# A change to a kernel

A Trainium2 kernel in raw Bass. Each change is traced through the code before it is run; then its result is given, and at the end why.

## The inputs

From the reference program:

~~~python
D_MODEL = 1024
BATCH = 1
SEQ = 512
DEPTH = 2
GRID_W = 64
CTX_LEN = 256
N_EVEN = (DEPTH + 1) // 2
N_ODD = DEPTH // 2
N_MOD = 6
ATT_WIDTH = D_MODEL // 2
HY_WIDTH = D_MODEL - ATT_WIDTH
ATT_V_DIM = 128
ATT_HEADS = ATT_WIDTH // ATT_V_DIM
ATT_QK_DIM = ATT_V_DIM // 2
Q_COLS = ATT_HEADS * 2 * ATT_QK_DIM
K_COLS = ATT_HEADS * 2 * ATT_QK_DIM
V_COLS = ATT_HEADS * ATT_V_DIM
KV_START = Q_COLS
HY_START = Q_COLS + K_COLS + V_COLS
HY_COLS = 3 * HY_WIDTH
IN_COLS = HY_START + HY_COLS
Q_BLOCK = 128
ROPE_BASE = 10000.0
HY_POS_EMB = 33
HY_FILTER_HIDDEN = 64
HY_SHORT_CONV = 3
HY_DECAY_TARGET = 1e-2
HY_FAST_DECAY_PCT = 0.3
HY_SLOW_DECAY_PCT = 1.5
HY_FILTER_STD = 0.005
POOL_WINDOWS = (2, 4, 8, 16)
POOL_GROUPS = len(POOL_WINDOWS)
POOL_GROUP_DIM = D_MODEL // POOL_GROUPS
D_FF = 4 * D_MODEL
NORM_EPS = 1e-6
SUBLN_EPS = 1e-5
LRU_WIDTH = D_MODEL
LRU_BLOCKS = 8
LRU_BLOCK_W = LRU_WIDTH // LRU_BLOCKS
CONV_W = 4
LRU_C = 8.0
MLA_HEADS = 8
QK_NOPE = 128
QK_ROPE = 64
def setup_inputs(seed=0):
    out = dict(first_inputs(seed))
    for name, value in second_inputs(seed + 1).items():
        if name != "x":
            out[name + "_2"] = value
    return out
def setup_inputs(seed=0):
    import zlib
    import numpy as np
    out = dict(_drawn_inputs(seed))
    spreads = {}
    factors = {'norm1_g': 3.292,
     'mix_b_out': 6.543,
     'lam_q1': 7.462,
     'lam_k1': 3.005,
     'lam_q2': 8.0,
     'lam_k2': 6.724,
     'subln_g': 5.003,
     'hy_conv_b': 8.0,
     'hy_pos_b1': 8.0,
     'hy_freq1': 8.0,
     'hy_pos_b2': 7.807,
     'hy_freq2': 8.0,
     'pool_scale': 4.847,
     'conv_b_2': 4.994,
     'lru_ba_2': 47.095,
     'lru_bx_2': 21.934,
     'q_norm_g_2': 8.0,
     'kv_norm_g_2': 8.0,
     'final_norm_g_2': 26.456}
    for name, (base, spread) in spreads.items():
        noise = np.random.default_rng([zlib.crc32(name.encode()), seed]).standard_normal(out[name].shape)
        drawn = base * np.exp(spread * noise) if base else spread * noise
        out[name] = jnp.asarray(drawn.astype(out[name].dtype))
    for name, factor in factors.items():
        out[name] = (out[name] * factor).astype(out[name].dtype)
    return out
~~~

## The kernel

This version passes the check below. Parts that the changes do not touch are left out, as marked.

~~~python
import math
import numpy as np
import concourse.bass as bass
from concourse import mybir
D, T, C = 1024, 512, 256
P = 128
KD = D // P
FF = 4 * D
F2 = -(-8 * D // (3 * 256)) * 256
SLOT = 2048
RING = 3
ADA_COLS = 384
ADA_N = 6 * D // ADA_COLS
ADA_DEEP = 4
CTX_ADA_N = -(-2 * D // ADA_COLS)
# ... lines 16 to 59 left out
        self.cols = {}
def make_stages():
# ... lines 62 to 71 left out
    for (i, s), count in zip(((0, 0), (0, 1), (1, 0), (1, 1), (2, 0), (2, 1)) + tuple((3, s) for s in range(5)),
                             (1, 1, 1, 1, 4, 4, 2, 2, 2, 1, 1)):
# ... lines 74 to 78 left out
    for n, first in enumerate((5, 9, 18)):
# ... lines 80 to 86 left out
        for (st, s), (after, t) in zip(section, section[1:]):
            full = tuple(n for layer, c, n, half in st.ada.get(s, ()) if half)
            if full:
                after.cols[t] = full
        assert not halves and not section[-1][0].ada.get(section[-1][1])
# ... lines 92 to 97 left out
class Signal:
    def __init__(self, nc, ctx, name, step=1):
        self.sem = ctx.enter_context(nc.semaphore(name))
        self.step, self.raised, self.seen = step, 0, {}
    def next(self, me, n=1):
        self.seen[me.name] = self.seen.get(me.name, 0) + n
        return self.seen[me.name] * self.step
class Engine:
# ... lines 106 to 108 left out
    def count(self, ins, sig):
        sig.raised += 1
        self.last = (sig, sig.raised)
        return ins
    def own(self):
        sig, n = self.last
        return sig.sem, n * sig.step
def build(nc, a, out):
# ... lines 117 to 121 left out
    with ctx:
        base0 = (nc.sbuf_base + 31) // 32 * 32
        total = (nc.sbuf_bytes_remaining - 64) // 4
        ctx.enter_context(nc.sbuf_tensor("slab", [P, total], f32))
        cursor = [base0]
        def place(name, shape, dt=f32, at=None):
            size = 4 * int(np.prod(shape[1:]))
            where = cursor[0] if at is None else at
            if at is None:
                cursor[0] += (size + 31) // 32 * 32
# ... lines 132 to 138 stand in the diff
        raw_at = cursor[0]
        raw = place("w_raw", [P, RING, SLOT])
        wl = place("w_lo", [P, RING, SLOT], f32r, at=raw_at)
        wh = place("w_hi", [P, RING, SLOT], f32r)
        small_at = cursor[0]
        small = place("small", [P, 8, T])
        big_at = cursor[0]
        big = place("big", [P, 32, T])
        ada_at = cursor[0]
        ada_w = place("ada_w", [P, 2, 4 * ADA_COLS])
        extra = place("extra", [P, 6, T], at=ada_at)
        staging = place("staging", [P, 2, T])
        rstd = place("rstd", [P, T])
        sq = place("squares", [P, 2, T])
        t1 = place("t1", [P, T])
        ones = place("ones", [P, P])
        ident = place("ident", [P, P])
        causal = place("causal", [P, P])
        acc = place("ada_acc", [P, ADA_COLS])
        vec = place("vec", [P, VEC_N])
        mods = place("mods", [P, 2, 48])
        modc = place("mods_ctx", [P, 3 * CTX_ADA_N])
        sc = place("sig_c", [P, 16])
        sc2 = place("silu_c", [P, 8, 2])
        gain = place("gain", [P, 8])
        gainc = place("gain_ctx", [P, 8])
        decay4 = place("lru_decay", [P, 16])
        cols = place("cols", [P, 32])
        sp = place("softplus", [P, 3, 16])
        shift_acc = place("shift_acc", [P, 2 * P])
        shift_out = place("shift_out", [P, 2])
        warm = place("warm", [P, 1])
        eps12 = place("eps12", [P, 1])
        eps_ones = place("eps_ones", [P, P])
        hid_h = place("hidden_hi", [P, 16, T], f32r, at=big_at)
        hid_l = place("hidden_lo", [P, 16, T], f32r, at=big_at + 4 * 16 * T)
        ch = place("ctx_hi", [P, KD, C], f32r, at=small_at)
        cz = place("ctx_mod", [P, KD, C], at=small_at + 4 * KD * C)
        cl = place("ctx_lo", [P, KD, C], f32r, at=small_at + 4 * KD * C)
        lamp, eps6, eps5, lame, neglam, postg = (cols[:, 0:2], cols[:, 2:3], cols[:, 3:4], cols[:, 4:6],
                                                 cols[:, 6:7], cols[:, 7:8])
        fb = cols[:, 8:10]
        sums, rsum = cols[:, 16:20], cols[:, 20:24]
        negmax = cols[:, 12:16]
        rowmax = cols[:, 24:28]
        ps = ctx.enter_context(nc.psum_tensor("psum", [P, 8, T], f32))
        def B(i, n=T):
            return ps[:, i, 0:n]
# ... lines 187 to 189 left out
        def S(name, step=1):
            if name not in signals:
                signals[name] = Signal(nc, ctx, name, step)
            return signals[name]
        def L(name):
            return S(name, 16)
        w_loaded = [L("w_loaded%d" % r) for r in range(RING)]
# ... lines 197 to 199 left out
        def acc_of(n):
            return sq[:, 0, 0:ADA_COLS] if n < LATE_N and n % 2 else acc[:, :]
        def ada_place(n):
            return (0, CTX_ADA_N + n) if n < LATE_N else ((n - LATE_N) // ADA_N + 1, (n - LATE_N) % ADA_N)
        slot_done = S("slot_done")
        evacuated = S("evacuated")
# ... lines 206 to 211 stand in the diff
        ada_read, ada_stored = S("ada_read"), S("ada_stored")
        mixed, mlp1, mlp2 = stages[0:5], stages[5:9], stages[9:13]
        apart = (0, 1)
        hybrid = [stages[13:22], stages[22:31]]
        sites = [Site(n, *x) for n, x in enumerate((
            (mlp1[0], (0, 24), True), (mlp2[0], (1, 24), False),
# ... lines 218 to 225 left out
        def unscaled(site):
            return (alone_h, alone_l) if site.apart else (xh, xl)
# ... lines 228 to 237 left out
        exp_rows = (big[:, 30, :], big[:, 31, :], sq[:, 0, :])
# ... lines 239 to 251 left out
        def _(eng):
            me = engines["sync"]
            me.e = eng
            def load(dst, src, sig):
                me.count(eng.dma_start(dst, src).then_inc(L(sig).sem, 16), L(sig))
            def load_first_ada(n):
                b = n % ADA_DEEP
                if n >= ADA_DEEP:
                    eng.wait_ge(ada_cols.sem, n - ADA_DEEP + 1)
                for half in range(2):
                    eng.dma_start(first_w[:, b, half, :], a["ada0"][2 * n + half]).then_inc(first_loaded[b].sem, 16)
# ... lines 263 to 266 left out
            def load_slot(st, s):
# ... lines 268 to 270 left out
                eng.dma_start(raw[:, g % RING, 0:st.floats], a["w%d" % st.index][s]).then_inc(w_loaded[g % RING].sem, 16)
                if g >= 2:
                    before, b = slots[g - 2]
                    for layer, c, n, half in before.ada.get(b, []):
                        load_ada(layer, c, n, half)
            def load_stage(st, first=0):
# ... lines 277 to 288 stand in the diff
                load_first_ada(n)
            load_slot(mixed[0], 1)
# ... lines 291 to 297 stand in the diff
                load_stage(st)
            load_slot(mixed[4], 0)
            load_slot(mixed[4], 1)
            eng.wait_ge(S("head1").sem, HEADS1)
            load(big[:, 0:4, :], a["dft_cos"].rearrange("(k p) t -> p k t", p=P), "dft_loaded")
            load(big[:, 4:8, :], a["dft_sin"].rearrange("(k p) t -> p k t", p=P), "dft_loaded")
            load(small[0:33, 6, 0:64], a["pos_w1"], "filter_loaded")
            load(extra[0:33, 0, :], a["pos_z"], "filter_loaded")
            load(small[0:64, 6, 64:128], a["pos_w2"], "filter_loaded")
            load(small[0:64, 4:6, :], a["pos_w3"].rearrange("p (a n) -> p a n", a=2), "filter_loaded")
            load(small[:, 0:4, :], a["decay"].rearrange("(k p) t -> p k t", p=P), "filter_loaded")
            eng.wait_ge(S("taps").sem, 4)
            load(small[:, 4:8, :], a["dft_sin_back"].rearrange("(k p) t -> p k t", p=P), "dft_back_loaded")
# ... lines 311 to 315 left out
            load(small[:, 4, :].bitcast(i32), a["pos2"], "pos2_loaded")
# ... lines 317 to 321 left out
            load(big[:, 8:12, :], a["pool_inv"].rearrange("g p t -> p g t"), "pool_loaded")
            load(big[:, 12:16, :], a["pool_w"].rearrange("p (a n) -> p a n", a=4), "pool_loaded")
            for st in mlp2:
                load_stage(st, 2 if st is mlp2[0] else 0)
            for l in range(2):
# ... lines 327 to 329 left out
                load(small[:, 0:4, :], a["lru_w"][l].rearrange("p (a n) -> p a n", a=4), "lru_loaded")
# ... lines 331 to 334 left out
                for pair in range(HEADS2 // 2):
                    if pair:
                        eng.wait_ge(S("proj_out").sem, 9 * (4 * l + pair))
                    load(w_q, a["w_uq"][l, pair].rearrange("k p n -> p k n"), "proj_loaded")
                    load(w_k, a["w_ukv"][l, pair, :, 0:256], "proj_loaded")
                    load(w_v, a["w_ukv"][l, pair, :, 256:512], "proj_loaded")
# ... lines 341 to 345 left out
            for k in range(KD):
                eng.wait_ge(S("out_ready").sem, k + 1)
                load(out[k * P:(k + 1) * P, :], h[:, k, :], "stored")
            eng.wait_ge(L("stored").sem, 16 * (KD))
        @block.tensor
        def _(eng):
            me = engines["tensor"]
            me.e = eng
            mm = nc.tensor.matmul
# ... lines 355 to 362 left out
            def three(o, w_h, w_l, x_h, x_l, first, last):
                mm(o, w_h, x_h, start=first, stop=False)
                mm(o, w_h, x_l, start=False, stop=False)
                return mm(o, w_l, x_h, start=False, stop=last)
            def slot(st, s, x_h, x_l, wait_k=None, x_read=None):
# ... lines 368 to 372 left out
                if st.name == "v":
                    for o in range(KEYS1 // P):
                        dst = ps[:, 2 * r + (0, 1, 4)[o // 2], (o % 2) * 256:(o % 2) * 256 + 256]
# ... lines 376 to 380 left out
                else:
                    for k in range(st.kt):
                        if wait_k:
                            wait_k(k)
                        for m in range(st.mt):
# ... lines 386 to 388 left out
                            if st.name == "k":
                                ins = three(B(4 + 2 * r + m, C), wh[:, b, w], wl[:, b, w], ch[:, k, :], cl[:, k, :], *ends)
# ... lines 391 to 399 left out
                    ada_column(n)
            def ada_column(n):
                for j in range(3):
                    at = 3 * (n % 2) + j
                    ins = mm(ps[:, 7, at:at + 1], acc_of(n)[:, j * P:(j + 1) * P], ones[:, 0:1],
                             start=True, stop=True)
# ... lines 406 to 418 stand in the diff
                    mm(B(6), ones[:], t1[:], start=True, stop=False)
                    mm(B(6), eps_ones[:], first_sum, start=False, stop=True)
                    ins = mm(B(5), ones[:], first_sum, start=True, stop=True)
                else:
                    ins = mm(B(6), ones[:], t1[:], start=True, stop=True)
                me.count(ins.then_inc(S("ssq_ready").sem, 1), S("ssq_ready"))
            def shift_columns(site):
                eng.wait_ge(S("shift_summed").sem, site.index + 1)
                for o in range(2):
                    ins = mm(ps[:, 4, o:o + 1], shift_acc[:, o * P:(o + 1) * P], ones[:, 0:1], start=True, stop=True)
                ins.then_inc(S("shift_cols").sem, 1)
            def products(st, x_h, x_l, first_waits=True):
                site = site_of.get(st.slot0)
                for s in range(st.slots):
# ... lines 433 to 439 left out
                    else:
                        slot(st, s, x_h, x_l, next_k if s == bool(site) and first_waits else None)
                    ada_columns(st.cols.get(s, ()))
            def mlp(section):
                for n, st in enumerate(section):
                    if st.kt == KD:
# ... lines 446 to 466 stand in the diff
            products(mixed[3], xh, xl, False)
            def scores1(n):
                hd, q = steps1[n]
                for c in range(2):
                    eng.wait_ge(S("exp1").sem, max(0, 2 * (n - 1) + c + 1))
                    r = slice(64 * c, 64 * c + 64)
                    mm(ps[:, 2 * c, :], big[r, hd, q * P:(q + 1) * P], KT1[r, hd, 0:T], start=True, stop=True)
# ... lines 474 to 480 stand in the diff
                for j in range(KEYS1 // P):
                    ins = mm(B(6), big[:, 10 + j, hd * P:(hd + 1) * P], small[:, j, :], start=j == 0, stop=j == 5)
                me.count(ins.then_inc(S("values1").sem, 1), S("values1"))
            def osum1():
                eng.wait_ge(S("osq1").sem, S("osq1").next(me))
                me.count(mm(B(7), ones[:], sq[:, 0, :], start=True, stop=True).then_inc(S("osum1").sem, 1), S("osum1"))
            scores1(0)
            for n, (hd, q) in enumerate(steps1):
# ... lines 489 to 496 left out
                for j in range(KEYS1 // P):
                    ins = nc.tensor.transpose(ps[:, 4 + j // 4, (j % 4) * P:(j % 4 + 1) * P],
                                              rows1(n)[:, j * P:(j + 1) * P], ident[:])
# ... lines 500 to 502 left out
            eng.wait_ge(L("filter_loaded").sem, L("filter_loaded").next(me, 5))
            eng.wait_ge(S("head1").sem, HEADS1)
            me.count(mm(ps[0:64, 0, :], small[0:33, 6, 0:64], extra[0:33, 0, :], start=True, stop=True).then_inc(S("pos_out").sem, 1), S("pos_out"))
            eng.wait_ge(S("sines").sem, S("sines").next(me))
            me.count(mm(ps[0:64, 1, :], small[0:64, 6, 64:128], extra[0:64, 1, :], start=True, stop=True).then_inc(S("pos_out").sem, 1), S("pos_out"))
            eng.wait_ge(S("sines").sem, S("sines").next(me))
            for t in range(4):
                eng.wait_ge(S("taps_used").sem, max(0, t - 1))
                for half in range(2):
                    ins = mm(B(2 + 2 * (t % 2) + half), extra[0:64, 2, t * P:(t + 1) * P], small[0:64, 4 + half, :],
                             start=True, stop=True)
                me.count(ins.then_inc(S("taps").sem, 1), S("taps"))
            for j in range(4):
                eng.wait_ge(S("u_turned").sem, max(0, j - 1))
                for t in range(4):
                    ins = nc.tensor.transpose(ps[:, 6 + j % 2, t * P:(t + 1) * P], big[:, 20 + j, t * P:(t + 1) * P], ident[:])
                me.count(ins.then_inc(S("u_turns").sem, 1), S("u_turns"))
            eng.wait_ge(L("dft_loaded").sem, L("dft_loaded").next(me, 2))
            eng.wait_ge(S("taps_used").sem, 4)
            eng.wait_ge(S("u_turned").sem, 4)
            for t in range(4):
                ins = mm(ps[0:1, 6, :], big[:, 4 + t, 0:1], big[:, 8 + t, :], start=t == 0, stop=t == 3)
            me.count(ins.then_inc(S("nyquist").sem, 1), S("nyquist"))
            for n in range(16):
                which, part, f = n // 8, n // 4 % 2, n % 4
                eng.wait_ge(S("spectrum_out").sem, max(0, n - 3))
                for t in range(4):
                    src = small[:, t, :] if which else big[:, 8 + 4 * part + t, :]
                    ins = mm(B(n % 4), big[:, 4 * part + t, f * P:(f + 1) * P], src, start=t == 0, stop=t == 3)
                me.count(ins.then_inc(S("spectrum").sem, 1), S("spectrum"))
            eng.wait_ge(L("dft_back_loaded").sem, L("dft_back_loaded").next(me))
# ... lines 534 to 543 left out
            eng.wait_ge(L("pool_loaded").sem, L("pool_loaded").next(me, 2))
            for n in range(KD):
# ... lines 546 to 548 left out
                for k in range(2):
                    at = (2 * g + k) * 256 + m * P
# ... lines 551 to 554 left out
            for l in range(2):
                products(hybrid[l][0], xh, xl)
                eng.wait_ge(L("lru_loaded").sem, L("lru_loaded").next(me))
                gates = [(st, s) for st in hybrid[l][1:4] for s in range(st.slots)]
                for n, (st, s) in enumerate(gates):
                    if n < KD:
# ... lines 561 to 565 left out
                        mm(B(bank + 1), LRU_W[:, 8 + t, :], big[:, t, :], start=True, stop=True).then_inc(S("gates_out").sem, 1)
                    if n == KD:
# ... lines 568 to 570 left out
                        mm(B(5), ones[:], latent2, start=True, stop=True).then_inc(S("latents_summed").sem, 1)
# ... lines 572 to 574 left out
                def proj2(pair, o):
                    if o == 0:
                        eng.wait_ge(L("proj_loaded").sem, L("proj_loaded").next(me, 3))
# ... lines 578 to 590 left out
                def scores2(i):
# ... lines 592 to 599 left out
                    mm(dst, qk[hd][:, q * P:keys], qk[3 + hd][:, 0:keys], start=True, stop=False)
                    mm(dst, qk[2][rows, q * P:keys], big[rows, 27, 0:keys], start=False, stop=True).then_inc(S("scores2").sem, 1)
                def values2(hd):
# ... lines 603 to 607 left out
                    for j in range(4):
                        ins = mm(ps[:, 7, j * P:T], v2[:, j, hd % 2 * P:(hd % 2 + 1) * P], extra[:, j, j * P:T],
# ... lines 610 to 616 left out
                for i in range(steps2):
# ... lines 618 to 620 left out
                    if pair + 1 < HEADS2 // 2:
                        for o in ahead.get(i % 8, ()):
# ... lines 623 to 628 left out
                    for j in range(q + 1):
                        ins = nc.tensor.transpose(ps[:, 5 + n % 2, j * P:(j + 1) * P],
                                                  exp_rows[n % 3][:, j * P:(j + 1) * P], ident[:])
                    ins.then_inc(S("turns2").sem, 1)
                values2(HEADS2 - 1)
                products(hybrid[l][4], xh, xl)
                mlp(hybrid[l][5:])
            row_sums()
        @block.scalar
        def _(eng):
            me = engines["scalar"]
# ... lines 640 to 656 stand in the diff
                eng.wait_ge(*me.own())
            def norm_his(outs, tiles):
                for o, x in zip(outs, tiles):
                    eng.wait_ge(S("y_ready").sem, S("y_ready").next(me))
                    me.count(act(o, x, ACT.Copy).then_inc(S("hi_ready").sem, 1), S("hi_ready"))
                    eng.wait_ge(*me.own())
            def ready_root():
                act(warm[:], eps12[:], ACT.Sqrt)
            def tile_part(m, site=None):
                before = sum_added.seen.get("scalar", 0)
                if site is merged:
                    if m:
                        eng.wait_ge(sum_added.sem, before + 2 * m - 2)
                    act(sq[:, 0, :] if m else first_sum, h[:, m, :], ACT.Square)
                    act(sq[:, 1, :] if m else t1[:], h[:, m, :], ACT.Square,
                        scale=V("final_g", m)).then_inc(part_squared.sem, 1)
                else:
                    if m >= 3:
                        eng.wait_ge(sum_added.sem, before + m - 2)
                    act(sq[:, m % 2, :] if m else t1[:], h[:, m, :], ACT.Square).then_inc(part_squared.sem, 1)
# ... lines 677 to 680 left out
            def root(site=None):
                eng.wait_ge(S("root_used").sem, S("root_ready").raised)
                eng.wait_ge(S("ssq_ready").sem, S("ssq_ready").next(me))
# ... lines 684 to 687 left out
            def scaled_his(site):
# ... lines 689 to 691 left out
                for k in range(KD):
# ... lines 693 to 699 left out
                    me.count(act(xh[:, k, :], sq[:, k % 2, :], ACT.Identity, bias=shift[:, k:k + 1]).then_inc(S("hi_ready").sem, 1), S("hi_ready"))
# ... lines 701 to 724 left out
            def lru_in(s, o, r, dst):
                if s == 0:
                    return act(dst, sq[:, o, :], ACT.Identity, bias=shift_out[:, o:o + 1])
                return act(dst, B(2 * r + o), ACT.Copy)
            def angle_sine(st, s):
                if st is mlp1[1] and s in (2, 4):
                    eng.wait_ge(S("angles2").sem, S("angles2").next(me))
                    at = small[:, 5 if s == 2 else 6, :]
                    me.count(act(at, at, ACT.Sin).then_inc(S("sines2").sem, 1), S("sines2"))
            def mlp(section, site=None):
                for st in section:
                    if st is section[-1]:
                        ready_root()
                    for s in range(st.slots):
# ... lines 739 to 744 left out
                        elif st.name == "up":
                            if g not in site_of:
                                eng.wait_ge(slot_done.sem, g + 1)
                            for o in range(2):
                                q = st.staged0 + 2 * s + o
                                eng.wait_ge(staging_used.sem, q - 1)
                                if g in site_of:
                                    ins = act(staging[:, q % 2, :], sq[:, o, :], ACT.Relu, bias=shift_out[:, o:o + 1])
# ... lines 753 to 756 left out
                                act(hid_h[:, 2 * s + o, :], staging[:, q % 2, :], ACT.Square).then_inc(hid_hi_ready.sem, 1)
                        elif st.name == "gateup":
                            if g in site_of:
                                ins = act(staging[:, s % 2, :], sq[:, 0, :], ACT.Silu, bias=shift_out[:, 0:1])
# ... lines 761 to 766 left out
            eng.wait_ge(L("vec_loaded").sem, L("vec_loaded").next(me))
            act(sc[:, 0:8], V("c", 0, 8), ACT.Sigmoid)
            me.count(act(sc[:, 8:16], V("c_ctx", 0, 8), ACT.Sigmoid).then_inc(S("sig_c").sem, 1), S("sig_c"))
            eng.wait_ge(*me.own())
            eng.wait_ge(S("consts_ready").sem, S("consts_ready").next(me))
            eng.wait_ge(S("sp_abs").sem, S("sp_abs").next(me))
            me.count(act(sp[:, 0, :], sp[:, 1, :], ACT.Exp, scale=-1.0).then_inc(S("sp_exp").sem, 1), S("sp_exp"))
            eng.wait_ge(*me.own())
            eng.wait_ge(S("lam_sums").sem, S("lam_sums").next(me))
            me.count(act(lame, ps[:, 0, 0:2], ACT.Exp).then_inc(S("lam_exp").sem, 1), S("lam_exp"))
            eng.wait_ge(*me.own())
            ctx_in = big[:, 0:4, :].rearrange("p a (b t) -> p (a b) t", t=C)
            norm_root([h[:, k, :] for k in range(KD)], T, D, eps6, {0: "x_loaded0", 4: "x_loaded1"})
            norm_root([ctx_in[:, k, :] for k in range(KD)], C, D, eps6, {0: "ctx_loaded"})
            split_hi(0)
            norm_his([xh[:, k, :] for k in range(KD)], [xz[:, k, :] for k in range(KD)])
            split_hi(1)
            norm_his([ch[:, k, :] for k in range(KD)], [cz[:, k, :] for k in range(KD)])
            ident_f = ACT.Identity
            stage(mixed[0], lambda s, o, r, dst: act(dst, B(2 * r + o), ident_f, bias=V("mix_b_in", 2 * s + o)))
            stage(mixed[1], lambda s, o, r, dst: act(
                dst[:, 0:T if o < 2 else C], B(2 * r + o) if o < 2 else B(4 + 2 * r + o - 2, C), ident_f,
                bias=V("mix_b_in", 4 + 2 * s + o % 2)))
            stage(mixed[2], lambda s, o, r, dst: act(
                dst[:, 0:256], ps[:, 2 * r + (0, 1, 4)[o // 2], (o % 2) * 256:(o % 2) * 256 + 256], ACT.Copy))
            stage(mixed[3], lambda s, o, r, dst: act(dst, B(2 * r + o), ident_f, bias=V("mix_b_in", 12 + 2 * s + o)))
            def exps1(n):
                for c in range(2):
# ... lines 795 to 801 left out
                    me.count(act(dst, ps[:, 2 * c:2 * c + 2, :].rearrange("p a t -> p (a t)")[:, 0:KEYS1],
                                         ACT.Exp, bias=negmax[:, 2 * (n % 2) + c:2 * (n % 2) + c + 1], scale=64 ** -0.5,
                                         accum_out=sums[:, 2 * (n % 2) + c:2 * (n % 2) + c + 1]).then_inc(S("exp1").sem, 1), S("exp1"))
                    eng.wait_ge(*me.own())
            def osq1(hd):
                eng.wait_ge(S("values1").sem, hd + 1)
                me.count(act(sq[:, 0, :], B(6), ACT.Square).then_inc(S("osq1").sem, 1), S("osq1"))
# ... lines 809 to 815 left out
            for n, (hd, q) in enumerate(steps1):
# ... lines 817 to 821 left out
                me.count(act(small[:, 0:6, q * P:(q + 1) * P],
                                        ps[:, 4:6, :].rearrange("p a t -> p (a t)")[:, 0:KEYS1].rearrange("p (j t) -> p j t", t=P),
# ... lines 824 to 842 left out
            me.count(act(sq[0:1, 0, :], ps[0:1, 6, :], ACT.Copy, scale=V("dft_scale", p=1)).then_inc(S("nyquist_read").sem, 1), S("nyquist_read"))
# ... lines 844 to 871 left out
            for l in range(2):
# ... lines 873 to 889 left out
                def latent_squares():
# ... lines 891 to 893 left out
                    act(latent2, big[:, 26, :], ACT.Square).then_inc(S("latents_squared").sem, 1)
# ... lines 895 to 926 left out
                def exps2(n):
# ... lines 928 to 931 left out
                    act(exp_rows[c][:, 0:keys], B(2 + c, keys), ACT.Exp, bias=negmax[:, c:c + 1], scale=192 ** -0.5,
# ... lines 933 to 937 left out
                for i in range(steps2):
                    n, pair, q = n0 + i, i // 8, i % 4
                    if pair + 1 < HEADS2 // 2:
                        for o in ahead.get(i % 8, ()):
# ... lines 942 to 958 left out
        @block.vector
        def _(eng):
            me = engines["vector"]
            me.e = eng
            v = nc.vector
            def inverse_root(n=T):
# ... lines 965 to 970 stand in the diff
                    me.count(v.tensor_tensor(o, x, rstd[:, 0:n], ALU.mult).then_inc(me.done.sem, 1), me.done)
                eng.wait_ge(*me.own())
                root_free()
            def modulated(tiles, g, shift, x_h, x_l):
                def low(k):
                    eng.wait_ge(S("hi_ready").sem, S("hi_ready").next(me))
                    me.count(v.tensor_tensor(x_l[k], tiles[k], x_h[k].bitcast(f32), ALU.subtract).then_inc(x_ready.sem, 1), x_ready)
                    eng.wait_ge(*me.own())
                for k, x in enumerate(tiles):
# ... lines 980 to 983 left out
                low(len(tiles) - 1)
            def split_norm(tiles, n, g, shift, x_h, x_l):
                inverse_root(n)
                def los(k):
                    eng.wait_ge(S("hi_ready").sem, S("hi_ready").next(me))
                    me.count(v.scalar_tensor_tensor(x_l[k], sq[:, k % 2, 0:n], shift[:, k:k + 1],
                                                          x_h[k].bitcast(f32), ALU.add, ALU.subtract).then_inc(x_ready.sem, 1), x_ready)
                    eng.wait_ge(*me.own())
                for k, x in enumerate(tiles):
                    ins = v.scalar_tensor_tensor(sq[:, k % 2, 0:n], x, g[:, k:k + 1], rstd[:, 0:n], ALU.mult, ALU.mult)
# ... lines 994 to 997 left out
                los(len(tiles) - 1)
            def part_sum(m, site=None):
                eng.wait_ge(part_squared.sem, part_squared.next(me))
                if m and site is merged:
                    me.count(v.tensor_tensor(first_sum, first_sum, sq[:, 0, :], ALU.add).then_inc(sum_added.sem, 1), sum_added)
                    eng.wait_ge(*me.own())
                    me.count(v.tensor_tensor(t1[:], t1[:], sq[:, 1, :], ALU.add).then_inc(sum_added.sem, 1), sum_added)
                    eng.wait_ge(*me.own())
                elif m:
                    me.count(v.tensor_tensor(t1[:], t1[:], sq[:, m % 2, :], ALU.add).then_inc(sum_added.sem, 1), sum_added)
# ... lines 1008 to 1027 left out
            def scale_tiles(site):
# ... lines 1029 to 1031 left out
                me.count(v.tensor_copy(shift_out[:], ps[:, 4, 0:2]).then_inc(me.done.sem, 1), me.done)
# ... lines 1033 to 1035 left out
                for o in range(2):
                    me.count(v.tensor_tensor(sq[:, o, :], B(2 * (site.g0 % 2) + o), rstd[:], ALU.mult).then_inc(scaled.sem, 1), scaled)
                    eng.wait_ge(*me.own())
                root_free()
            def root_free():
                me.count(v.tensor_copy(cols[:, 31:32], cols[:, 30:31]).then_inc(S("root_used").sem, 1), S("root_used"))
# ... lines 1042 to 1047 left out
            def rope(dst, src, cos, sin, free=None):
                me.count(v.stream_shuffle(t1[:], src, [(j + 16) % 32 for j in range(32)]).then_inc(me.done.sem, 1), me.done)
                eng.wait_ge(*me.own())
                me.count(v.tensor_tensor(sq[:, 1, :], src, cos, ALU.mult).then_inc(me.done.sem, 1), me.done)
# ... lines 1052 to 1056 left out
            def reduce_angle(dst, x, turn, scratch, p=P):
                me.count(v.tensor_scalar(scratch, x, 1.0 / (2 * math.pi), float(turn), ALU.mult, ALU.add).then_inc(me.done.sem, 1), me.done)
# ... lines 1059 to 1069 left out
                if turn:
                    me.count(v.tensor_scalar(dst, dst, turn * 2 * math.pi, None, ALU.add).then_inc(me.done.sem, 1), me.done)
# ... lines 1072 to 1091 left out
            def used(ins, q, wait=False):
# ... lines 1093 to 1096 left out
            def ada_products(layer, n, half):
                c = sc2[:, :, 0] if layer < 2 else V("c_2", 0, 8)
                eng.wait_ge(ada_loaded[half].sem, 16 * (n + 1))
                for k in range(4):
                    w = ada_w[:, half, k * ADA_COLS:(k + 1) * ADA_COLS]
                    kk, to = 4 * half + k, acc_of(n)
# ... lines 1103 to 1112 left out
                if half:
                    me.count(v.tensor_copy(cols[:, 11:12], cols[:, 30:31]).then_inc(acc_ready.sem, 1), acc_ready)
            def ada_store(layer, c, n):
                at = 3 * (n % 2)
                me.count(v.tensor_tensor(mods[:, layer % 2, 3 * c:3 * c + 3], ps[:, 7, at:at + 3], V("ada_b%d" % layer, 3 * c, 3),
                                         ALU.add).then_inc(ada_stored.sem, 1), ada_stored)
            def modulation(st, s):
                if s in st.cols:
                    eng.wait_ge(ada_cols.sem, CTX_ADA_N + st.cols[s][-1] + 1)
# ... lines 1122 to 1125 left out
            def rotary2(st, s):
                if st is mlp1[1] and s == 1:
                    eng.wait_ge(L("pos2_loaded").sem, L("pos2_loaded").next(me))
                    me.count(v.tensor_copy(sq[:, 0, :], small[:, 4, :].bitcast(i32)).then_inc(me.done.sem, 1), me.done)
                    eng.wait_ge(*me.own())
                    me.count(v.tensor_scalar(small[:, 7, :], sq[:, 0, :], 0.0, None, ALU.is_equal).then_inc(me.done.sem, 1), me.done)
                    eng.wait_ge(*me.own())
                    me.count(v.tensor_scalar(sq[:, 0, :], sq[:, 0, :], V("inv_freq"), None, ALU.mult).then_inc(me.done.sem, 1), me.done)
                    eng.wait_ge(*me.own())
                    me.count(reduce_angle(small[:, 5, :], sq[:, 0, :], 0.25, t1[:]).then_inc(S("angles2").sem, 1), S("angles2"))
                    eng.wait_ge(*me.own())
                if st is mlp1[1] and s == 3:
                    me.count(reduce_angle(small[:, 6, :], sq[:, 0, :], 0, t1[:]).then_inc(S("angles2").sem, 1), S("angles2"))
# ... lines 1139 to 1143 left out
            def mlp(section, gate, next_gain, site=None):
                buf, col = gate
                for st in section:
                    if st is section[-1]:
                        next_gain()
                    for s in range(st.slots):
                        g, r = st.slot0 + s, (st.slot0 + s) % 2
                        split_ahead(st, s)
                        if st.name == "up":
                            for o in range(2):
                                q, k = st.staged0 + 2 * s + o, 2 * s + o
                                eng.wait_ge(evacuated.sem, st.evac0 + 2 * s + o + 1)
                                used(v.tensor_tensor(t1[:], staging[:, q % 2, :], staging[:, q % 2, :], ALU.mult), q, wait=True)
# ... lines 1157 to 1215 left out
            x_hi, x_lo = [xh[:, k, :] for k in range(KD)], [xl[:, k, :] for k in range(KD)]
            me.count(v.memset(ones[:], 1.0).then_inc(me.done.sem, 1), me.done)
# ... lines 1218 to 1220 left out
            me.count(v.memset(cols[:, 30:31], 0.0).then_inc(me.done.sem, 1), me.done)
# ... lines 1222 to 1228 left out
            eng.wait_ge(L("vec_loaded").sem, L("vec_loaded").next(me))
            me.count(v.tensor_tensor(lamp[0:64, :], V("lam", 0, 4, 64).rearrange("p (a b) -> p a b", b=2)[:, :, 0],
# ... lines 1231 to 1238 left out
            me.count(v.tensor_tensor(sc2[:, :, 0], sc[:, 0:8], V("c", 0, 8), ALU.mult).then_inc(me.done.sem, 1), me.done)
            eng.wait_ge(*me.own())
            me.count(v.tensor_tensor(sc2[:, :, 1], sc[:, 8:16], V("c_ctx", 0, 8), ALU.mult).then_inc(S("silu_ready").sem, 1), S("silu_ready"))
# ... lines 1242 to 1265 left out
            eng.wait_ge(S("lam_exp").sem, S("lam_exp").next(me))
            me.count(v.tensor_tensor(neglam, lame[:, 1:2], lame[:, 0:1], ALU.subtract).then_inc(me.done.sem, 1), me.done)
            eng.wait_ge(*me.own())
            me.count(v.tensor_scalar(neglam, neglam, -LAM_INIT, None, ALU.add).then_inc(me.done.sem, 1), me.done)
            eng.wait_ge(*me.own())
            me.count(v.tensor_scalar(postg, V("subln_g"), 1.0 - LAM_INIT, None, ALU.mult).then_inc(me.done.sem, 1), me.done)
            eng.wait_ge(*me.own())
            me.count(v.tensor_tensor(fb[0:64, 0:1], V("pos_b1", p=64), V("freq1", p=64), ALU.mult).then_inc(me.done.sem, 1), me.done)
            eng.wait_ge(*me.own())
            me.count(v.tensor_tensor(fb[0:64, 1:2], V("pos_b2", p=64), V("freq2", p=64), ALU.mult).then_inc(me.done.sem, 1), me.done)
# ... lines 1276 to 1285 stand in the diff
            gains(gain[:, :], mods[:, 0, 8:16], V("norm1_g0", 0, 8))
            modulated(x_mod, gain, mods[:, 0, 0:8], x_hi, x_lo)
            split_lo(1)
            me.count(v.tensor_tensor(modc[:], turned[:, :, 1], V("ada_b0", 0, 3 * CTX_ADA_N), ALU.add).then_inc(me.done.sem, 1), me.done)
            eng.wait_ge(*me.own())
            gains(gainc[:, :], modc[:, 8:16], V("norm1_g0", 0, 8))
            modulated(ctx_mod, gainc, modc[:, 0:8], [ch[:, k, :] for k in range(KD)], [cl[:, k, :] for k in range(KD)])
            eng.wait_ge(L("rope1_loaded").sem, L("rope1_loaded").next(me))
            eng.wait_ge(L("vbias_loaded").sem, L("vbias_loaded").next(me))
            for s in range(2):
                for o in range(2):
                    staged(mixed[0], s, o, lambda x, q: used(rope(big[:, 2 * s + o, :], x, big[:, 28, :], big[:, 29, :]), q))
                modulation(mixed[0], s)
            for s in range(2):
                for o in range(4):
                    hd = 2 * s + o % 2
                    if o < 2:
                        staged(mixed[1], s, o, lambda x, q: used(rope(KT1[:, hd, 0:T], x, big[:, 28, :], big[:, 29, :]), q))
                    else:
                        staged(mixed[1], s, o, lambda x, q: used(v.tensor_copy(KT1[:, hd, T:KEYS1], x[:, 0:C]), q))
                modulation(mixed[1], s)
            for s in range(2):
                for o in range(6):
                    c = slice(s * 256, s * 256 + 256)
                    staged(mixed[2], s, o, lambda x, q: used(
                        v.tensor_tensor(big[:, 10 + o, c], x[:, 0:256], big[:, 30, c], ALU.add), q))
                modulation(mixed[2], s)
            for s in range(6):
                for o in range(2):
                    j = 2 * s + o
                    dst = big[:, 16 + j, :] if j < 8 else t1[:]
                    def conv(x, q):
# ... lines 1318 to 1321 left out
                        used(v.scalar_tensor_tensor(dst[:, 0:T - 1], x[:, 1:T], V("conv_w2", j), dst[:, 0:T - 1],
# ... lines 1323 to 1328 left out
            me.count(v.tensor_copy(cols[:, 29:30], cols[:, 30:31]).then_inc(S("proj1_ready").sem, 1), S("proj1_ready"))
            eng.wait_ge(*me.own())
            def max1(n):
                for c in range(2):
                    at = 2 * (n % 2) + c
                    eng.wait_ge(S("scores1").sem, S("scores1").next(me))
                    me.count(v.reduce_max(rowmax[:, at:at + 1], ps[:, 2 * c:2 * c + 2, :].rearrange("p a t -> p (a t)")[:, 0:KEYS1], AX).then_inc(me.done.sem, 1), me.done)
                    eng.wait_ge(*me.own())
                    me.count(v.tensor_scalar(negmax[:, at:at + 1], rowmax[:, at:at + 1], -(64 ** -0.5), None, ALU.mult).then_inc(S("negmax1").sem, 1), S("negmax1"))
                    eng.wait_ge(*me.own())
            def combine1(n):
                at = 2 * (n % 2)
                eng.wait_ge(S("exp1").sem, S("exp1").next(me, 2))
                me.count(v.reciprocal(rsum[:, at:at + 2], sums[:, at:at + 2]).then_inc(me.done.sem, 1), me.done)
                eng.wait_ge(*me.own())
                me.count(v.tensor_tensor(rsum[:, at + 1:at + 2], rsum[:, at + 1:at + 2], neglam, ALU.mult).then_inc(me.done.sem, 1), me.done)
                eng.wait_ge(*me.own())
                me.count(v.tensor_scalar(rows1(n), rows1(n), rsum[:, at:at + 1], None, ALU.mult).then_inc(me.done.sem, 1), me.done)
# ... lines 1347 to 1350 left out
            def head1(hd):
# ... lines 1352 to 1356 left out
                me.count(v.tensor_copy(xh[:, hd, :], t1[:]).then_inc(S("head1").sem, 1), S("head1"))
                eng.wait_ge(*me.own())
                me.count(v.tensor_tensor(xl[:, hd, :], t1[:], xh[:, hd, :].bitcast(f32), ALU.subtract).then_inc(x_ready.sem, 1), x_ready)
# ... lines 1360 to 1375 left out
            eng.wait_ge(L("filter_loaded").sem, L("filter_loaded").next(me, 5))
            for t in range(4):
# ... lines 1378 to 1381 left out
                me.count(v.tensor_tensor(sq[:, 1, :], B(bank + 1), small[:, t, :], ALU.mult).then_inc(me.done.sem, 1), me.done)
                eng.wait_ge(*me.own())
                if t == 0:
                    me.count(v.memset(sq[0:1, 1, :], 0.0).then_inc(me.done.sem, 1), me.done)
                    eng.wait_ge(*me.own())
                me.count(v.tensor_tensor(big[:, 8 + t, :], t1[:], sq[:, 1, :], ALU.add).then_inc(me.done.sem, 1), me.done)
                eng.wait_ge(*me.own())
                me.count(v.tensor_tensor(big[:, 12 + t, :], t1[:], sq[:, 1, :], ALU.subtract).then_inc(S("taps_used").sem, 1), S("taps_used"))
# ... lines 1390 to 1392 left out
            me.count(v.tensor_copy(big[0:1, 28, :], sq[0:1, 0, :]).then_inc(me.done.sem, 1), me.done)
            eng.wait_ge(*me.own())
            for f in range(4):
# ... lines 1396 to 1398 left out
                me.count(v.tensor_tensor(sq[:, 1, :], us, kr, ALU.mult).then_inc(me.done.sem, 1), me.done)
# ... lines 1400 to 1402 left out
                me.count(v.tensor_tensor(us, us, sq[:, 1, :], ALU.add).then_inc(me.done.sem, 1), me.done)
# ... lines 1404 to 1434 left out
            eng.wait_ge(L("pool_loaded").sem, L("pool_loaded").next(me, 2))
# ... lines 1436 to 1477 left out
            for l in range(2):
                eng.wait_ge(ada_stored.sem, LATE_N + (2 + l) * ADA_N)
                scale_tiles(sites[2 + 2 * l])
                for s in range(4):
                    for o in range(2):
                        j = 2 * s + o
                        dst = big[:, j, :]
                        def conv4(x, q):
# ... lines 1486 to 1492 left out
                            used(v.scalar_tensor_tensor(dst[:, 3:T], x[:, 0:T - 3], w(0), dst[:, 3:T], ALU.mult, ALU.add), q, wait=True)
                            me.count(v.tensor_copy(cols[:, 28:29], cols[:, 30:31]).then_inc(S("conv_ready").sem, 1), S("conv_ready"))
# ... lines 1495 to 1544 left out
                eng.wait_ge(L("causal_loaded").sem, 16 * (1))
# ... lines 1546 to 1662 left out
        both = np.stack([gate.reshape(D, F2 // P, P), up.reshape(D, F2 // P, P)], 2).reshape(D, 2 * F2)
# ... lines 1664 to 1699 left out
        .reshape(2, P, 384) for q in range(4)]) for n in range(2)]))
# ... lines 1701 to 1716 left out
~~~

## The check

Each version is built for the chip and then run in the instruction-level simulator with its race detector on. The run must end, and the outputs must be finite and agree with the reference within bounds. A version can fail by a data race, a semaphore race, a deadlock, NaN or inf, wrong values, a read of memory that it has not written, or a refusal by the build. The simulator fills memory that was never written with NaN and refuses most reads of bytes that still belong to an earlier tile. The race detector takes semaphore waits and drains, with what follows from them, as order. Queue order serves between TensorE's matmuls and transposes, except in the row-tile case below; on another engine it does not order a compute instruction's write after an earlier compute instruction's read, whatever the distance. It also counts as data races, when nothing orders them, two engines on one PSUM bank and 32-partition quadrant, reads included; two matmuls from different row tiles of one tiling mode into one bank and quadrant; and two Pool instructions in which different Q7 cores both read or both write the same 16 partitions, the cores being counted from each operand's start partition. A wait on an engine's compute instruction covers its earlier compute instructions. Most reads of SBUF or PSUM bytes last written under another tensor's name are refused, padding included.

## Change 1, to the kernel above

~~~diff
--- before.py
+++ after.py
@@ -132,7 +132,10 @@
                 assert cursor[0] <= base0 + 4 * total, (name, cursor[0])
             return nc.alloc_sbuf_tensor_at(name, list(shape), dt, offset=where)
         h = place("residual", [P, KD, T])
-        xh = place("x_hi", [P, KD, T], f32r)
+        first_at = cursor[0]
+        first_home = place("first_rows", [P, CTX_ADA_N, ADA_COLS])
+        xh = place("x_hi", [P, KD, T], f32r, at=first_at)
+        cursor[0] = first_at + 4 * KD * T
         xz_at = cursor[0]
         xz = place("x_mod", [P, KD, T])
         xl = place("x_lo", [P, KD, T], f32r, at=xz_at)
@@ -206,6 +209,7 @@
         staging_used = S("staging_used")
         x_ready = S("x_ready")
         ada_loaded = [L("ada_loaded0"), L("ada_loaded1")]
+        first_rows = first_home[0:2, :, :]
         first_loaded = [L("first_loaded%d" % b) for b in range(ADA_DEEP)]
         first_w = big[:, 4:28, :].rearrange("p a t -> p (a t)").rearrange("p (b h n) -> p b h n", b=ADA_DEEP, h=2)
         ada_used, acc_ready, ada_cols = S("ada_used"), S("acc_ready"), S("ada_cols")
@@ -277,12 +281,14 @@
                 for s in range(first, st.slots):
                     load_slot(st, s)
             load(vec[:], a["vec"], "vec_loaded")
+            load(ident[:], a["ident"], "ident_loaded")
+            load_first_ada(0)
             for half in range(2):
                 k4 = slice(4 * half, 4 * half + 4)
                 load(h[:, k4, :], a["xT"].rearrange("(k p) t -> p k t", p=P)[:, k4, :], "x_loaded%d" % half)
             load(big[:, 0:4, :].rearrange("p a (b t) -> p (a b) t", t=C),
                  a["ctxT"].rearrange("(k p) t -> p k t", p=P), "ctx_loaded")
-            for n in range(ADA_DEEP):
+            for n in range(1, ADA_DEEP):
                 load_first_ada(n)
             load_slot(mixed[0], 0)
             for n in range(ADA_DEEP, CTX_ADA_N):
@@ -291,7 +297,6 @@
             load(big[:, 28:30, :], a["rope1"].rearrange("b p t -> p b t"), "rope1_loaded")
             load(big[:, 30, :], a["v_bias"], "vbias_loaded")
             load_slot(mixed[1], 0)
-            load(ident[:], a["ident"], "ident_loaded")
             load(causal[:], a["causal"], "causal_loaded")
             load_stage(mixed[1], 1)
             for st in mixed[2:4]:
@@ -406,13 +411,17 @@
                 ins.then_inc(ada_cols.sem, 1)
             def first_ada(n):
                 eng.wait_ge(first_loaded[n % ADA_DEEP].sem, 32 * (n // ADA_DEEP + 1))
-                for j in range(3):
-                    at = 8 + 6 * n + 2 * j
-                    for kk in range(KD):
-                        w = kk % 4 * ADA_COLS + j * P
-                        ins = mm(ps[:, 7, at:at + 2], first_w[:, n % ADA_DEEP, kk // 4, w:w + P], sc2[:, kk, :],
-                                 start=kk == 0, stop=kk == KD - 1)
+                for kk in range(KD):
+                    at = kk % 4 * ADA_COLS
+                    ins = mm(ps[0:2, n, 0:ADA_COLS], sc2[:, kk, :], first_w[:, n % ADA_DEEP, kk // 4, at:at + ADA_COLS],
+                             start=kk == 0, stop=kk == KD - 1)
                 ins.then_inc(ada_cols.sem, 1)
+            def turn(n):
+                eng.wait_ge(ada_used.sem, n + 1)
+                for t in range(3):
+                    ins = mm(ps[:, 7, 8 + 6 * n + 2 * t:10 + 6 * n + 2 * t], first_rows[0:2, n, t * P:(t + 1) * P],
+                             ident[0:2, 0:2], start=True, stop=True)
+                return ins
             def row_sums(site=None):
                 eng.wait_ge(sum_added.sem, sum_added.next(me, 2 * (KD - 1) if site is merged else KD - 1))
                 if site is merged:
@@ -446,21 +455,24 @@
                         products(st, xh, xl, first_waits=n == 0)
                     else:
                         products(st, hid_h, hid_l)
-            def square_sums(tiles, n=T):
-                for k in range(tiles):
-                    eng.wait_ge(S("sq_ready").sem, S("sq_ready").next(me))
-                    ins = mm(B(6, n), ones[:], sq[:, k % 2, 0:n], start=k == 0, stop=k == tiles - 1)
-                    if k < tiles - 1:
-                        me.count(ins.then_inc(S("sq_used").sem, 1), S("sq_used"))
-                me.count(ins.then_inc(S("ssq_ready").sem, 1), S("ssq_ready"))
+            def first_sum_of(n):
+                eng.wait_ge(S("sq_summed").sem, S("sq_summed").next(me))
+                me.count(mm(B(6, n), ones[:], t1[:, 0:n], start=True, stop=True).then_inc(S("ssq_ready").sem, 1), S("ssq_ready"))
             eng.wait_ge(S("consts_ready").sem, S("consts_ready").next(me))
             me.count(mm(ps[:, 0, 0:2], ones[0:64, :], lamp[0:64, :], start=True, stop=True).then_inc(S("lam_sums").sem, 1), S("lam_sums"))
-            square_sums(KD)
             eng.wait_ge(S("silu_ready").sem, S("silu_ready").next(me))
+            eng.wait_ge(L("ident_loaded").sem, L("ident_loaded").next(me))
             first_ada(0)
-            square_sums(KD, C)
-            for n in range(1, CTX_ADA_N):
+            first_ada(1)
+            first_sum_of(T)
+            turn(0)
+            first_ada(2)
+            turn(1)
+            first_sum_of(C)
+            for n in range(3, CTX_ADA_N):
                 first_ada(n)
+                turn(n - 1)
+            me.count(turn(CTX_ADA_N - 1).then_inc(S("ada_turned").sem, 1), S("ada_turned"))
             products(mixed[0], xh, xl)
             products(mixed[1], xh, xl)
             products(mixed[2], xh, xl, False)
@@ -474,7 +486,6 @@
                     me.count(mm(ps[:, 2 * c + 1, 0:C], big[r, hd, q * P:(q + 1) * P],
                                            KT1[r, hd, T:KEYS1], start=True, stop=True).then_inc(S("scores1").sem, 1), S("scores1"))
             eng.wait_ge(S("proj1_ready").sem, S("proj1_ready").next(me))
-            eng.wait_ge(L("ident_loaded").sem, L("ident_loaded").next(me))
             def values1(hd):
                 eng.wait_ge(S("turned1").sem, 4 * hd + 4)
                 eng.wait_ge(S("head1").sem, hd)
@@ -640,17 +651,15 @@
             me.e = eng
             act = nc.scalar.activation
             def norm_root(tiles, n, width, eps, loaded):
-                used = S("sq_used").seen.get("scalar", 0)
-                before = S("ssq_ready").seen.get("scalar", 0)
-                eng.wait_ge(S("ssq_ready").sem, before)
+                added = S("sq_added").seen.get("scalar", 0)
+                eng.wait_ge(S("ssq_ready").sem, S("ssq_ready").seen.get("scalar", 0))
                 for k, x in enumerate(tiles):
                     if k in loaded:
                         eng.wait_ge(L(loaded[k]).sem, 16)
-                    if k >= 2:
-                        eng.wait_ge(S("sq_used").sem, max(0, used + k - 1))
-                    me.count(act(sq[:, k % 2, 0:n], x, ACT.Square).then_inc(S("sq_ready").sem, 1), S("sq_ready"))
-                    eng.wait_ge(*me.own())
-                S("sq_used").seen["scalar"] = used + len(tiles) - 1
+                    if k >= 3:
+                        eng.wait_ge(S("sq_added").sem, added + k - 2)
+                    act(sq[:, k % 2, 0:n] if k else t1[:, 0:n], x, ACT.Square).then_inc(S("sq_ready").sem, 1)
+                S("sq_added").seen["scalar"] = added + len(tiles) - 1
                 eng.wait_ge(S("ssq_ready").sem, S("ssq_ready").next(me))
                 eng.wait_ge(S("root_used").sem, S("root_ready").raised)
                 me.count(act(rstd[:, 0:n], B(6, n), ACT.Sqrt, bias=eps, scale=1.0 / width).then_inc(S("root_ready").sem, 1), S("root_ready"))
@@ -965,6 +974,17 @@
                 eng.wait_ge(S("root_ready").sem, S("root_ready").next(me))
                 me.count(v.reciprocal(rstd[:, 0:n], rstd[:, 0:n]).then_inc(me.done.sem, 1), me.done)
                 eng.wait_ge(*me.own())
+            def summed(tiles, n):
+                for k in range(tiles):
+                    eng.wait_ge(S("sq_ready").sem, S("sq_ready").next(me))
+                    if k:
+                        sig = S("sq_added")
+                        me.count(v.tensor_tensor(t1[:, 0:n], t1[:, 0:n], sq[:, k % 2, 0:n], ALU.add).then_inc(sig.sem, 1), sig)
+                        eng.wait_ge(*me.own())
+                me.count(v.tensor_copy(cols[:, 10:11], cols[:, 30:31]).then_inc(S("sq_summed").sem, 1), S("sq_summed"))
+            def row_copy(n):
+                eng.wait_ge(ada_cols.sem, n + 1)
+                v.tensor_copy(first_rows[:, n, :], ps[0:2, n, 0:ADA_COLS]).then_inc(ada_used.sem, 1)
             def normed(tiles, n, outs):
                 inverse_root(n)
                 for x, o in zip(tiles, outs):
@@ -1276,10 +1296,18 @@
             eng.wait_ge(*me.own())
             ctx_in = big[:, 0:4, :].rearrange("p a (b t) -> p (a b) t", t=C)
             x_mod, ctx_mod = [xz[:, k, :] for k in range(KD)], [cz[:, k, :] for k in range(KD)]
+            summed(KD, T)
+            row_copy(0)
+            summed(KD, C)
+            row_copy(1)
             normed(h_tiles, T, x_mod)
+            row_copy(2)
             normed([ctx_in[:, k, :] for k in range(KD)], C, ctx_mod)
+            row_copy(3)
             split_lo(0)
-            eng.wait_ge(ada_cols.sem, CTX_ADA_N)
+            row_copy(4)
+            row_copy(5)
+            eng.wait_ge(S("ada_turned").sem, S("ada_turned").next(me))
             turned = ps[:, 7, 8:8 + 6 * CTX_ADA_N].rearrange("p (m b) -> p m b", b=2)
             me.count(v.tensor_tensor(mods[:, 0, 0:3 * CTX_ADA_N], turned[:, :, 0], V("ada_b0", 0, 3 * CTX_ADA_N), ALU.add).then_inc(me.done.sem, 1), me.done)
             eng.wait_ge(*me.own())
~~~

### Trace

1. The hunks, in order.
 - Placement: `first_home` [P, 6, 384] laid at `first_at`; `xh` aliased there; the cursor is reset to `first_at + 16384`.
 - Names: `first_rows = first_home[0:2, :, :]`.
 - Sync: `ident` and `load_first_ada(0)` move up; the old ident load is dropped.
 - PE: `first_ada` now writes `ps[0:2, n, 0:384]`; the new `turn` writes bank 7; `first_sum_of` replaces `square_sums`; the order of the start-up work changes; the ident wait moves earlier.
 - Scalar: `norm_root` puts its first square into `t1` and waits on `sq_added`.
 - Vector: new `summed` and `row_copy`; new calls before the modulation; a wait on `ada_turned` replaces the wait `ada_cols` 6.

2. Space and aliasing. CTX_ADA_N = ceil(2048/384) = 6. `first_home` takes 6·384·4 = 9216 bytes per partition, inside the 16384 of `xh`, and the cursor ends where it did before. Is `xh` written while `turn` still reads the rows? Scalar writes `xh` in `norm_his` only after `y_ready`. Vector does `modulated(x_mod, ...)` after the wait on `ada_turned`, which rides on the last `turn(5)` matmul. The rows are written by `row_copy` under the name `first_home` and read under it by `turn`, which waits `ada_used >= n + 1`. That closes the aliasing.

3. Shapes. `sc2[:, kk, :]` is [128, 2] stationary and the moving slice is [128, 384], so the output is [2, 384] in one bank (1536 bytes of 2048). For kk = 0..7, `at` = 0, 384, 768, 1152 twice, with `kk // 4` choosing the half. `turn` multiplies a [2, 128] stationary by `ident[0:2, 0:2]`, giving [128, 2]: the transpose, at column 8 + 6n + 2t. At n = 5, t = 2 that is columns 42:44; `turned` spans 8:44. The layout agrees with the (m, b) view that vector reads.

4. The squares. Scalar writes k = 0 into `t1`, k = 1 into sq1, k = 2 into sq0, and k = 3 into sq1 after `sq_added >= added + 1`, which vector raises after reading sq1. At k = 7 it waits for added + 5, the read of k = 5. Seven additions are raised per call, and `seen` advances by `len(tiles) - 1` = 7. The second call starts with a wait on `ssq_ready` 1, whose matmul waited on `sq_summed`, raised after the last add; so `t1` and both `sq` halves are free. Bank 6: `first_sum_of(C)` waits for the second `sq_summed`, which needs `sq_ready` values raised after scalar's first Sqrt and its `eng.wait_ge(*me.own())`. These are ordered.

5. Deadlock. PE: first_ada(0), first_ada(1), sum T, turn(0), first_ada(2), turn(1), sum C, then the loop. Vector: summed T, row_copy(0), summed C, row_copy(1), normed T, row_copy(2), normed ctx, row_copy(3), split_lo(0), and the last two copies. turn(1) needs `ada_used` 2, so it needs summed C; scalar supplies those squares once `ssq_ready` is 1, already issued by PE. The second Sqrt needs `root_used` 1, raised in `normed(h_tiles, ...)`, ahead of the point where vector needs it. Loads 4 and 5 wait for `ada_cols` 1 and 2. No cycle appears among the printed waits.

6. Bank 0. It is used just before by `mm(ps[:, 0, 0:2], ones[0:64, :], lamp[0:64, :], ...)`, and scalar reads it: `act(lame, ps[:, 0, 0:2], ACT.Exp)`. The new `first_ada(0)` writes `ps[0:2, 0, 0:384]`: same bank, quadrant 0, and columns 0:2 of partitions 0 and 1 are the very words that scalar reads. What orders that read before the write? Between the two PE instructions stand three waits: `silu_ready`, `ident_loaded`, and `first_loaded[0]` at 32.

7. Test each.
 - `ident_loaded` and `first_loaded[0]` come from sync, straight after the `vec` load; for n = 0 the `ada_cols` wait is skipped. Nothing of scalar's is behind them.
 - `silu_ready` comes from vector's product of `sc[:, 8:16]`, which depends on scalar's `sig_c`. Scalar raises `sig_c` first, then goes through `consts_ready`, `sp_exp` and `lam_sums`, and only then issues `lam_exp`.
 - Vector waits for `lam_exp` at the printed line before `neglam`, after raising `silu_ready`. Could lines left out (1231 to 1238) make vector wait for something later on scalar? Scalar's first signal after `lam_exp` is `sq_ready`, which vector first takes in `summed`, later still.
 So none of the three covers the Exp.

8. What the removal took away. Formerly `square_sums(KD)` stood before `silu_ready`, and its waits on `sq_ready` followed scalar's `lam_exp` and its own-wait; also, `first_ada(0)` wrote bank 7 only. Now the first PE wait that implies `lam_exp` is in `first_sum_of(T)`, after `first_ada(0)` and `first_ada(1)`. The Trainium skill's PSUM page says that the hardware does not arbitrate a TensorE write against a ScalarE read of one bank × quadrant and that semaphores must guard by bank. Here the read and the write share bytes as well. A long weight DMA may hide the overlap in time, but no semaphore states the order.

9. Remaining banks. Banks 1 to 5 have no reader other than `row_copy(n)`, which waits `ada_cols >= n + 1` while PE moves to other banks; `products(mixed[0], ...)` returns to the low banks with x operands that come after `ada_turned`, itself after all the copies. Bank 7 is read by vector only after `ada_turned`. `turn` uses row tile 0, as does everything else here, so no second row tile enters the bank. `cols[:, 10:11]` lies in no named range that is printed.

10. Weighing. The layout, arithmetic, square chain and semaphore cycle hold. The unordered pair in bank 0, `lam_exp`'s read against `first_ada(0)`'s write, is met at the start on every schedule, since the missing edge does not depend on timing. The expected failure is a data race on PSUM bank 0.

Verdict before the run: it fails with a data race (chance of passing: 5 in 100).

### Result

The version failed with a data race.

~~~text
PsumBankConflict: PSUM bank conflict (core 0): PE WRITE(psum) and the earlier Activation READ(psum) both use PSUM bank 0, partitions 0-31, and nothing orders them: the earlier instruction is Activation instruction #4 and engine PE is only synchronized with Activation instructions through #2.
Prior Instruction I-12106 : ACT Activation wait:S[lam_sums]>=1 out=[dt.float32@cols_77_set+4:[[32, 128], [1, 2]]] in=[dt.float32@psum_set:[[4096, 128], [1, 2]], 0, 1, 0] func=ActivationFunctionType.Exp  update:S[lam_exp]++1
Current Instruction I-796 :  PE Matmult wait:S[first_loaded0]>=32 out=[dt.float32@psum_set:[[4096, 2], [1, 384]]] in=[dt.float32@big_58_set+2048:[[16384, 128], [1, 384]], dt.float32@silu_c_73_set:[[16, 128], [1, 2]]] start_tensor_calc=True stop_tensor_calc=False tile_size=(128, 32) tile_position=(0, 0) 
~~~

## Trying a fix

Trace step 7 found this: no wait before `first_ada(0)` covers `lam_exp`. The message's `I-12106` reads `psum` words 0:2; `I-796` writes 384 words there, synchronized only through Activation #2, not #4. PE needs a direct wait. Likely same slip: `row_copy` raises `ada_used`, which left-out counts may share.

~~~diff
--- before.py
+++ after.py
@@ -418,5 +418,5 @@
                 ins.then_inc(ada_cols.sem, 1)
             def turn(n):
-                eng.wait_ge(ada_used.sem, n + 1)
+                eng.wait_ge(S("row_copied").sem, n + 1)
                 for t in range(3):
                     ins = mm(ps[:, 7, 8 + 6 * n + 2 * t:10 + 6 * n + 2 * t], first_rows[0:2, n, t * P:(t + 1) * P],
@@ -462,4 +462,5 @@
             me.count(mm(ps[:, 0, 0:2], ones[0:64, :], lamp[0:64, :], start=True, stop=True).then_inc(S("lam_sums").sem, 1), S("lam_sums"))
             eng.wait_ge(S("silu_ready").sem, S("silu_ready").next(me))
+            eng.wait_ge(S("lam_exp").sem, S("lam_exp").next(me))
             eng.wait_ge(L("ident_loaded").sem, L("ident_loaded").next(me))
             first_ada(0)
@@ -985,5 +986,5 @@
             def row_copy(n):
                 eng.wait_ge(ada_cols.sem, n + 1)
-                v.tensor_copy(first_rows[:, n, :], ps[0:2, n, 0:ADA_COLS]).then_inc(ada_used.sem, 1)
+                v.tensor_copy(first_rows[:, n, :], ps[0:2, n, 0:ADA_COLS]).then_inc(S("row_copied").sem, 1)
             def normed(tiles, n, outs):
                 inverse_root(n)
~~~

`lam_exp` is raised once, by the very instruction that reads bank 0, so PE's wait orders that read before `first_ada(0)`. It needs only `lam_sums`, issued earlier on PE, and start-up work that waits for nothing later, so no cycle appears. The separate `row_copied` signal reaches 6 and leaves any left-out count on `ada_used` as it was; it costs one semaphore. The remaining risk is a fault in left-out lines that the first error hid, perhaps on `t1` or `cols[:, 10:11]`. Chance of passing: 83 in 100.

The patched version passed the check.

The run confirms that the patch cures the race; the patched version was not run on a chip. It gives up the overlap of scalar's Exp with `first_ada(0)` on PE. The `row_copied` hunks rest on a guess at left-out uses of `ada_used`, and no run tested them alone, so neither that hazard nor their need is proven. Giving the `lamp` product a bank that no `first_ada` writes would be another place to mend.

## Why change 1 failed

The Trainium skill's PSUM page states the rule: guard PSUM by bank and quadrant, since the hardware does not hold back a TensorE write against a ScalarE read there. Before the change, `square_sums(KD)` waited on `sq_ready`, raised after scalar's own wait on `lam_exp`, and `first_ada` wrote bank 7.

On hardware the unordered pair can do harm in two ways. If the two accesses meet, the run can end with error 1004 and wrong read data. If the write lands first, `lame` is false on two partitions. The wait for the weight DMA may hide both; no run on a chip tested this.

The trace in hindsight. Steps 6 to 8 decided it and hold.

Recounted: columns 42:44, seven `sq_added` per call, 9216 of 16384 bytes, all right. The part of step 7 on `silu_ready` rested partly on left-out lines between `lam` and `sc2`; the message settles it. The patched version also leaves the square chain, the `xh` alias and the chain of waits without a complaint in the simulator.

To carry over. When a change moves a matmul output into another PSUM bank, or drops or reorders a wait on PE, list for each affected write the earlier accesses by other engines to that bank and quadrant, and for each the wait or chain of waits that orders it before the write.
